# A change to a kernel

A Trainium2 kernel in Tile for eight cores. Each change is traced through the code before it is run; then its result is given, and at the end why.

## The inputs

From the reference program:

~~~python
D_MODEL = 1024
BATCH = 1
SEQ = 1024
DEPTH = 1
A_HEAD_DIM = 64
A_WIDTH = D_MODEL // 2
A_HEADS = A_WIDTH // A_HEAD_DIM
CHUNK = 128
B_HEAD_DIM = 64
B_WIDTH = D_MODEL // 2
B_HEADS = B_WIDTH // B_HEAD_DIM
DILATED_PATTERNS = ((128, 1), (512, 4), (2048, 16))
BAND_BLOCK = 128
MIX_WIDTH = A_WIDTH + B_WIDTH
IN_COLS = 2 * A_WIDTH + 3 * B_WIDTH
N_EXPERTS = 32
TOP_K = 4
D_EXPERT = D_MODEL
SWIGLU_ALPHA = 1.702
SWIGLU_LIMIT = 7.0
MOE_BLOCK = 128
DN_ALPHA = (2 * DEPTH) ** 0.25
DN_BETA = (8 * DEPTH) ** -0.25
LN_EPS = 1e-5
kernel_name = "hybrid_sgu_dilated_attn_moe_deepnorm"
_first_inputs = setup_float32
_narrow_inputs = setup_float32
~~~

The reference program's inputs, by name, type and shape, before any split over the cores:

~~~text
x: bfloat16 [1, 1024, 1024]
w_in: bfloat16 [1, 1024, 2560]
sgu_w: bfloat16 [1, 8, 128, 128]
sgu_b: bfloat16 [1, 8, 128]
sgu_ln_g: bfloat16 [1, 512]
sgu_ln_b: bfloat16 [1, 512]
mix_norm_g: bfloat16 [1, 1024]
w_out: bfloat16 [1, 1024, 1024]
ln1_g: bfloat16 [1, 1024]
ln1_b: bfloat16 [1, 1024]
w_router: bfloat16 [1, 1024, 32]
b_router: bfloat16 [1, 32]
w_gate: bfloat16 [1, 32, 1024, 1024]
b_gate: bfloat16 [1, 32, 1024]
w_up: bfloat16 [1, 32, 1024, 1024]
b_up: bfloat16 [1, 32, 1024]
w_down: bfloat16 [1, 32, 1024, 1024]
b_down: bfloat16 [1, 32, 1024]
ln2_g: bfloat16 [1, 1024]
ln2_b: bfloat16 [1, 1024]
~~~

## The kernel

This version passes the check below.

~~~python
import math
import concourse.bass as bass
import concourse.tile as tile
from concourse import mybir
from concourse.masks import make_identity
FP32 = mybir.dt.float32
BF16 = mybir.dt.bfloat16
FP16 = mybir.dt.float16
I32 = mybir.dt.int32
U32 = mybir.dt.uint32
ALU = mybir.AluOpType
ACTF = mybir.ActivationFunctionType
AX = mybir.AxisListType
MESH = ("core_a", "core_b", "hbm")
GROUP = [list(range(8))]
P = 128
D = 1024
NT = 8
HD = 64
NE = 4
CAP = 256
ALPHA = 2.0**0.25
EPS = 1e-5
def input_shard_spec():
    return {
        "sgu_w": (None, MESH, None, None),
        "sgu_b": (None, MESH, None),
        "sgu_ln_g": (None, MESH),
        "sgu_ln_b": (None, MESH),
        "w_gate": (None, MESH, None, None),
        "b_gate": (None, MESH, None),
        "w_up": (None, MESH, None, None),
        "b_up": (None, MESH, None),
        "w_down": (None, MESH, None, None),
        "b_down": (None, MESH, None),
    }
def exchange(tc, dst, src, **pattern):
    with tc.collective(replica_groups=GROUP, shared_outs=[dst], sems=1) as cc:
        (recv,) = cc.sems
        inc = cc.remote_dma_broadcast_einops(dst, src, remote_sem=recv, **pattern)
        cc.wait_inc(recv, inc, acquire=[dst])
def kernel(tc, ins, outs):
    nc = tc.nc
    pid = nc.partition_id()
    out = outs[0]
    x = ins["x"][0]
    w_in = ins["w_in"][0]
    MM = nc.tensor.matmul
    hall = nc.dram_tensor("hall", [NT * P, D], BF16)
    yacc = [nc.dram_tensor(f"yacc{i}", [NT * P + 2 * P, D // 2], BF16) for i in range(2)]
    def after(inst, other):
        tc.add_manual_dep(
            inst.ins, other.ins.name, mybir.DependencyInfo(mybir.DependencyClass.Sync, mybir.DependencyReason.DATA),
            reason="keeps the DMA engines free for what comes before",
        )
    with (
        tc.sbuf_pool(name="const", bufs=1) as cp,
        tc.sbuf_pool(name="wts", bufs=7) as wp,
        tc.manual_schedule(),
    ):
        xs = wp.tile([P, NT, D], BF16, name="xs", tag="w")
        ident = cp.tile([P, P], BF16, name="ident")
        ident16 = cp.tile([P, P], FP16, name="ident16")
        ones = cp.tile([P, P], BF16, name="ones")
        below = cp.tile([P, P], BF16, name="below")
        slots = cp.tile([P, CAP], BF16, name="slots")
        nhalf = cp.tile([P, 8], FP32, name="nhalf")
        zero = cp.tile([P, 256], BF16, name="zero")
        ln1g = cp.tile([P, D], BF16, name="ln1g")
        ln1b = cp.tile([P, D], BF16, name="ln1b")
        wr = cp.tile([P, 8, 32], BF16, name="wr")
        br = cp.tile([1, 32], BF16, name="br")
        cols = cp.tile([P, 105], FP32, name="cols")
        h32 = cp.tile([P, D], FP32, name="h32")
        mix = cp.tile([P, NT, 2, HD], BF16, name="mix")
        rcv = cp.tile([P, 2, NT, HD], BF16, name="rcv")
        hrow = cp.tile([P, D], BF16, name="hrow")
        gsend = cp.tile([P, NT, 2 * NE], BF16, name="gsend")
        gown = cp.tile([P, NT, 2 * NE], BF16, name="gown")
        info = cp.tile([P, NT, NE, 4], BF16, name="info")
        mask = cp.tile([P, NT, NE], BF16, name="mask")
        incl = [cp.tile([P, NT, NE], BF16, name=f"incl{i}") for i in range(3)]
        posm = cp.tile([P, NT, NE], FP32, name="posm")
        cnt_i = cp.tile([P, NE + 1], I32, name="cnt_i")
        gidx = cp.tile([P, NE, 2], I32, name="gidx")
        sidx = cp.tile([P, NE, 2], I32, name="sidx")
        sgate = cp.tile([P, NE, 2], FP32, name="sgate")
        dummy = cp.tile([P, 2], FP32, name="dummy")
        lst = cp.tile([P, 2, 4], FP32, name="lst")
        tok = cp.tile([P, 2], FP32, name="tok")
        bad = cp.tile([P, 2], FP32, name="bad")
        ohs = [cp.tile([P, CAP], BF16, name=f"oh{r}") for r in range(NT)]
        outTs = [cp.tile([P, 8, CAP], BF16, name=f"outT{i}") for i in range(2)]
        gus = [cp.tile([P, 3, CAP], BF16, name=f"gus{i}") for i in range(3)]
        def rsqrt(t, n):
            nc.gpsimd.tensor_tensor(t, t, nhalf[:, 0:n], ALU.pow)
        pieces = [(e, nm, q) for e in range(NE) for nm in ("w_gate", "w_up", "w_down") for q in range(8)]
        wtiles = {}
        issued = []
        def stream(n, hold=None):
            for _ in range(min(n, len(pieces))):
                e, nm, q = pieces.pop(0)
                if q == 0:
                    wtiles[nm, e] = wp.tile([P, 8, D], BF16, name=f"{nm}{e}", tag="w")
                i = nc.sync.dma_start(out=wtiles[nm, e][:, q, :], in_=ins[nm][0, e, q * P : (q + 1) * P, :])
                if hold is not None:
                    after(i, hold)
                if len(issued) >= 4:
                    after(i, issued[-4])
                issued.append(i)
        with tc.sbuf_pool(name="front", bufs=1) as fp:
            wi = fp.tile([P, 8, 320], BF16, name="wi")
            sw = fp.tile([P, P], BF16, name="sw")
            rows = fp.tile([105, P], BF16, name="rows")
            sg = fp.tile([P, HD], BF16, name="sg")
            sbeta = fp.tile([P, HD], BF16, name="sbeta")
            xown = fp.tile([P, D], BF16, name="xown")
            xT = fp.tile([P, 8, NT * P], BF16, name="xT")
            uv = fp.tile([P, NT, P], FP32, name="uv")
            va = fp.tile([P, NT, HD], BF16, name="va")
            vc = fp.tile([P, NT, HD], BF16, name="vc")
            vn = fp.tile([P, NT, HD], BF16, name="vn")
            qT = fp.tile([HD, NT * P], BF16, name="qT")
            kT = fp.tile([HD, NT * P], BF16, name="kT")
            wT = fp.tile([P, P], BF16, name="wT")
            hb = fp.tile([P, 1], FP32, name="hb")
            mv = fp.tile([P, NT, 2], FP32, name="mv")
            rs = fp.tile([P, NT], FP32, name="rs")
            strip = fp.tile([P, 8, P], FP16, name="strip")
            def load_x(n):
                nc.sync.dma_start(out=xs[:, n, :], in_=x[n * P : (n + 1) * P, :])
            def load_wi(j):
                off = (0, 512, 2048, 1024, 1536)[j]
                nc.sync.dma_start(
                    out=wi[:, :, j * 64 : (j + 1) * 64],
                    in_=w_in[:, bass.ds(pid * 64 + off, 64)].rearrange("(k p) c -> p k c", p=P),
                )
            for step in (0, "u", 1, "v", "a", 2, "q", "k", 3, 4, 5, 6, 7):
                if isinstance(step, int):
                    load_x(step)
                else:
                    load_wi("uvaqk".index(step))
            nc.sync.dma_start(out=sg[:], in_=ins["sgu_ln_g"][0].partition_broadcast(P))
            nc.sync.dma_start(out=sbeta[:], in_=ins["sgu_ln_b"][0].partition_broadcast(P))
            nc.sync.dma_start(out=sw[:], in_=ins["sgu_w"][0, 0])
            for j, nm in enumerate(("b_gate", "b_up", "b_down")):
                nc.sync.dma_start(
                    out=rows[j * 32 : j * 32 + 32, :], in_=ins[nm][0].rearrange("e (f p) -> (e f) p", p=P)
                )
            nc.sync.dma_start(out=rows[96:104, :], in_=ins["mix_norm_g"][0].rearrange("(k p) -> k p", p=P))
            nc.sync.dma_start(out=rows[104:105, :], in_=ins["sgu_b"][0])
            wo = wp.tile([P, 8, D], BF16, name="wo", tag="w")
            for q in range(8):
                nc.sync.dma_start(out=wo[:, q, :], in_=ins["w_out"][0, q * P : (q + 1) * P, :])
            nc.sync.dma_start(out=xown[:], in_=x[bass.ds(pid * P, P), :])
            for t, nm in ((ln1g, "ln1_g"), (ln1b, "ln1_b")):
                nc.sync.dma_start(out=t[:], in_=ins[nm][0].partition_broadcast(P))
            nc.sync.dma_start(out=wr[:], in_=ins["w_router"][0].rearrange("(k p) e -> p k e", p=P))
            nc.sync.dma_start(out=br[:], in_=ins["b_router"][:, :])
            stream(10)
            nc.vector.memset(zero[:], 0.0)
            warm = cp.tile([1, 8], FP32, name="warm")
            nc.scalar.activation(warm[:], zero[0:1, 0:8], ACTF.Exp)
            make_identity(nc, ident[:])
            with tc.sbuf_pool(name="maskp", bufs=1) as mp:
                dist = mp.tile([P, P], FP32, name="dist")
                nc.gpsimd.iota(
                    dist[:], pattern=[[-1, P]], base=0, channel_multiplier=1, allow_small_or_imprecise_dtypes=True
                )
                disti = mp.tile([P, P], I32, name="disti")
                nc.gpsimd.iota(disti[:], pattern=[[-1, P]], base=P, channel_multiplier=1)
                nc.vector.tensor_copy(ident16[:], ident[:])
                nc.vector.memset(nhalf[:], -0.5)
                modi = mp.tile([P, 2, P], I32, name="modi")
                m16 = mp.tile([P, P], FP32, name="m16")
                m4 = mp.tile([P, P], FP32, name="m4")
                for i, (m, t) in enumerate(((15, m16), (3, m4))):
                    nc.vector.tensor_scalar(modi[:, i, :], disti[:], m, None, ALU.bitwise_and)
                    nc.vector.tensor_scalar(t[:], modi[:, i, :], 0.0, None, ALU.is_equal)
                le = mp.tile([P, P], FP32, name="le")
                nc.vector.tensor_scalar(le[:], dist[:], 0.0, None, ALU.is_le)
                cnt = mp.tile([P, 5, P], FP16, name="cnt")
                tmp = mp.tile([P, P], FP32, name="tmp")
                nc.vector.tensor_copy(cnt[:, 0, :], m16[:])
                nc.vector.tensor_tensor(tmp[:], m4[:], le[:], ALU.mult)
                nc.vector.tensor_tensor(cnt[:, 1, :], tmp[:], m16[:], ALU.add)
                nc.vector.tensor_tensor(cnt[:, 2, :], m4[:], m16[:], ALU.add)
                nc.vector.tensor_tensor(cnt[:, 3, :], cnt[:, 2, :], le[:], ALU.add)
                nc.vector.tensor_scalar(tmp[:], dist[:], 0.0, None, ALU.is_ge)
                nc.vector.scalar_tensor_tensor(cnt[:, 4, :], cnt[:, 2, :], 1.0, tmp[:], ALU.add, ALU.mult)
                lw = mp.tile([P, 5, P], FP16, name="lw")
                lt = mp.tile([P, 5, P], FP16, name="lt")
                nc.vector.tensor_scalar(lw[:], cnt[:], 0.0, -30000.0, ALU.is_equal, ALU.mult)
                for c in (2.0, 3.0):
                    nc.vector.tensor_scalar(lt[:], cnt[:], c, math.log(c), ALU.is_equal, ALU.mult)
                    nc.vector.tensor_tensor(lw[:], lw[:], lt[:], ALU.add)
                nc.gpsimd.tensor_copy(strip[:, 3:5, :], lw[:, 1:3, :])
                nc.gpsimd.tensor_copy(strip[:, 5:8, :], lw[:, 2:5, :])
                nc.gpsimd.tensor_copy(strip[:, 0:3, :], lw[:, 0:1, :].to_broadcast([P, 3, P]))
            with (
                tc.sbuf_pool(name="fwork", bufs=2) as fw,
                tc.psum_pool(name="pst", bufs=2) as pst,
                tc.psum_pool(name="pso", bufs=2) as pso,
            ):
                keep = {}
                pool = {}
                def spin(t, n):
                    for _ in range(n):
                        MM(t, zero[:, 0:P], zero[:], start=True, stop=True)
                def flip(n):
                    tp = (pso if n % 2 else pst).tile([P, 8, P], BF16, name="tp", tag="o" if n % 2 else "tp")
                    for k in range(8):
                        nc.tensor.transpose(tp[:, k, :], xs[:, n, k * P : (k + 1) * P], ident[:])
                    if n in (1, 3):
                        nc.scalar.copy(xT[:, :, n * P : (n + 1) * P], tp[:])
                    else:
                        nc.vector.tensor_copy(xT[:, :, n * P : (n + 1) * P], tp[:])
                def project(g):
                    c0 = g * 256
                    pu = pool["u"].tile([P, 512], FP32, name="pu", tag="pu", bufs=3)
                    pq = pst.tile([P, 512], FP32, name="pq", tag="tp")
                    if g > 1:
                        spin(pq[:, 256:512], 4)
                    for t in range(2):
                        for k in range(8):
                            MM(
                                pu[:, t * 192 : t * 192 + 192], xT[:, k, c0 + t * P : c0 + t * P + P], wi[:, k, 0:192],
                                start=k == 0, stop=k == 7,
                            )
                    keep["pu", g] = pu[:, 0:384].rearrange("p (t c) -> p t c", t=2)
                    gelu_a(g)
                    for k in range(8):
                        MM(pq[:, 0:256], wi[:, k, 192:320], xT[:, k, c0 : c0 + 256], start=k == 0, stop=k == 7)
                    nc.scalar.mul(qT[:, c0 : c0 + 256], pq[0:HD, 0:256], HD**-0.5)
                    nc.scalar.copy(kT[:, c0 : c0 + 256], pq[HD:P, 0:256])
                def gelu_a(g):
                    pu = keep["pu", g]
                    sq = fw.tile([P, 2, P], FP32, name="sq")
                    nc.scalar.activation(sq[:], pu[:, :, 0:P], ACTF.Square)
                    nc.gpsimd.tensor_scalar(sq[:], sq[:], 0.044715, 1.0, ALU.mult, ALU.add)
                    nc.scalar.copy(va[:, 2 * g : 2 * g + 2, :], pu[:, :, P:192])
                    keep["sq", g] = sq
                def gelu_b(g):
                    th = fw.tile([P, 2, P], FP32, name="th")
                    nc.vector.tensor_tensor(th[:], keep["sq", g][:], keep["pu", g][:, :, 0:P], ALU.mult)
                    nc.scalar.activation(th[:], th[:], ACTF.Tanh, scale=math.sqrt(2.0 / math.pi))
                    keep["th", g] = th
                def gelu_c(g):
                    nc.vector.scalar_tensor_tensor(
                        uv[:, 2 * g : 2 * g + 2, :], keep["th", g][:], 1.0, keep["pu", g][:, :, 0:P], ALU.add, ALU.mult
                    )
                    for n in (2 * g, 2 * g + 1):
                        st = fw.tile([P, 6], FP32, name="st", bufs=4)
                        nc.vector.bn_stats(st[:], uv[:, n, HD:P])
                        nc.vector.bn_aggr(mv[:, n, :], st[:])
                def scores(i):
                    nk = (i + 1) * P
                    s = pool["s"].tile([P, 512 if i < 4 else NT * P], FP32, name="s", tag="s", bufs=1 if i < 4 else 2)
                    for c0 in range(0, nk, 512):
                        w = min(512, nk - c0)
                        MM(s[:, c0 : c0 + w], qT[:, i * P : (i + 1) * P], kT[:, c0 : c0 + w], start=True, stop=False)
                        b0 = 7 - i + c0 // P
                        MM(s[:, c0 : c0 + w], ident16[:], strip[:, b0 : b0 + w // P, :], start=False, stop=True)
                    nm = fw.tile([P, 1], FP32, name="nm", bufs=4)
                    nc.vector.tensor_reduce(nm[:], s[:, 0:nk], AX.X, ALU.max, negate=True)
                    pr = fw.tile([P, NT * P], BF16, name="pr", bufs=3)
                    l = fw.tile([P, 1], FP32, name="l", bufs=4)
                    nc.scalar.activation(pr[:, 0:nk], s[:, 0:nk], ACTF.Exp, bias=nm[:], accum_out=l[:])
                    keep["p", i] = pr, l
                def weigh_a(i):
                    pr, l = keep["p", i]
                    pt = pst.tile([P, NT, P], BF16, name="pt", tag="tp")
                    ptb = fw.tile([P, NT, P], BF16, name="ptb", bufs=3)
                    for j in range(i + 1):
                        nc.tensor.transpose(pt[:, j, :], pr[:, j * P : (j + 1) * P], ident[:])
                    if i in (3, 5, 7):
                        nc.scalar.copy(ptb[:, 0 : i + 1, :], pt[:, 0 : i + 1, :])
                    else:
                        nc.vector.tensor_copy(ptb[:, 0 : i + 1, :], pt[:, 0 : i + 1, :])
                    keep["pt", i] = ptb
                def weigh_b(i):
                    ptb = keep["pt", i]
                    o = pso.tile([P, 512], FP32, name="o", tag="o")
                    spin(o[:, 256:512], 4)
                    for j in range(i + 1):
                        MM(o[:, 0:HD], ptb[:, j, :], va[:, j, :], start=j == 0, stop=j == i)
                    rl = fw.tile([P, 1], FP32, name="rl", bufs=4)
                    nc.vector.reciprocal(rl[:], keep["p", i][1][:])
                    nc.vector.tensor_scalar(mix[:, i, 1, :], o[:, 0:HD], rl[:], None, ALU.mult)
                def gate_prep():
                    tps = pst.tile([P, 8, P], BF16, name="tps", tag="tp")
                    nc.tensor.transpose(tps[:, 0, :], sw[:], ident[:])
                    nc.tensor.transpose(tps[:, 1, 0:105], rows[:], ident[0:105, 0:105])
                    nc.scalar.mul(wT[:], tps[:, 0, :], 0.5)
                    nc.scalar.copy(cols[:], tps[:, 1, 0:105])
                    nc.gpsimd.tensor_scalar(cols[:, 32:64], cols[:, 32:64], 1.0, None, ALU.add)
                    nc.gpsimd.affine_select(
                        out=wT[:], in_=wT[:], compare_op=ALU.is_ge, fill=0.0, base=0, pattern=[[1, P]],
                        channel_multiplier=-1,
                    )
                    nc.gpsimd.tensor_scalar(hb[:], cols[:, 104:105], 0.5, None, ALU.mult)
                def gate_norm():
                    bc = lambda t: t.unsqueeze(2).to_broadcast([P, NT, HD])
                    nc.gpsimd.tensor_tensor(uv[:, :, HD:P], uv[:, :, HD:P], bc(mv[:, :, 0]), ALU.subtract)
                    nc.gpsimd.tensor_scalar(rs[:], mv[:, :, 1], 4.0 * EPS, None, ALU.add)
                    rsqrt(rs[:], 8)
                    nc.gpsimd.tensor_tensor(vc[:], uv[:, :, HD:P], bc(rs[:]), ALU.mult)
                def gate():
                    bc = lambda t: t[:].unsqueeze(1).to_broadcast([P, NT, HD])
                    nc.vector.tensor_tensor(vc[:], vc[:], bc(sg), ALU.mult)
                    nc.vector.tensor_tensor(vn[:], vc[:], bc(sbeta), ALU.add)
                    pg = pso.tile([P, 512], FP32, name="pg", tag="o")
                    MM(pg[:], wT[:], vn[:], start=True, stop=True)
                    nc.vector.scalar_tensor_tensor(
                        mix[:, :, 0, :], pg[:].rearrange("p (n c) -> p n c", n=NT), hb[:], uv[:, :, 0:HD], ALU.add, ALU.mult
                    )
                with tc.psum_pool(name="ps1", bufs=2) as ps1:
                    pool["s"] = pool["u"] = ps1
                    idle = ps1.tile([P, 512], FP32, name="idle", tag="pu", bufs=3)
                    spin(idle[:, 0:256], 24)
                    flip(0)
                    flip(1)
                    flip(2)
                    project(0)
                    flip(3)
                    gelu_b(0)
                    flip(4)
                    project(1)
                    gelu_c(0)
                    flip(5)
                    gelu_b(1)
                    scores(0)
                    flip(6)
                    project(2)
                    gelu_c(1)
                    flip(7)
                    gelu_b(2)
                    scores(1)
                    weigh_a(0)
                    project(3)
                    gelu_c(2)
                    nc.vector.tensor_scalar(h32[:], xown[:], ALPHA, None, ALU.mult)
                    weigh_b(0)
                    gelu_b(3)
                    weigh_a(1)
                    scores(2)
                    weigh_b(1)
                    gelu_c(3)
                    weigh_a(2)
                    scores(3)
                    gate_norm()
                    gate_prep()
                with tc.psum_pool(name="pss", bufs=2) as pss:
                    pool["s"] = pss
                    scores(7)
                    weigh_b(2)
                    weigh_a(3)
                    scores(6)
                    weigh_b(3)
                    weigh_a(7)
                    scores(5)
                    gate()
                    weigh_b(7)
                    weigh_a(6)
                    scores(4)
                    weigh_b(6)
                    weigh_a(5)
                    weigh_b(5)
                    weigh_a(4)
                    weigh_b(4)
                    idle = pso.tile([P, 512], FP32, name="idle2", tag="o")
                    spin(idle[:, 0:256], 10)
            nc.gpsimd.memset(ones[:], 1.0)
            nc.gpsimd.memset(below[:], -1.0)
            nc.gpsimd.affine_select(
                out=below[:], in_=below[:], compare_op=ALU.is_ge, fill=0.0, base=0, pattern=[[-1, P]],
                channel_multiplier=1,
            )
            nc.gpsimd.iota(
                slots[:], pattern=[[1, CAP]], base=0, channel_multiplier=0, allow_small_or_imprecise_dtypes=True
            )
            nc.gpsimd.iota(
                info[:, :, :, 0], pattern=[[0, NT], [0, NE]], base=1, channel_multiplier=1,
                allow_small_or_imprecise_dtypes=True,
            )
            nc.gpsimd.iota(
                info[:, :, :, 1], pattern=[[1, NT], [0, NE]], base=0, channel_multiplier=0,
                allow_small_or_imprecise_dtypes=True,
            )
            nc.gpsimd.iota(
                dummy[:], pattern=[[P, 2]], base=NT * P, channel_multiplier=1, allow_small_or_imprecise_dtypes=True
            )
            exchange(tc, rcv[:], mix[:], rearrange="R p S a f -> S p a R f")
        with (
            tc.sbuf_pool(name="tok", bufs=1) as fp,
            tc.psum_pool(name="ps3", bufs=1) as pp,
        ):
            junk = fp.tile([P, NT, HD], BF16, name="junk")
            junk2 = fp.tile([P, NT, HD], BF16, name="junk2")
            ss = fp.tile([P, 2], FP32, name="ss")
            rr = fp.tile([P, 2], FP32, name="rr")
            mxT = fp.tile([P, NT, P], BF16, name="mxT")
            tp = pp.tile([P, 8, P], BF16, name="tp3")
            for k in range(8):
                j = k % 4
                nc.tensor.transpose(tp[:, k, :], rcv[:, k // 4, 2 * j : 2 * j + 2, :], ident[:])
            gain = cols[:, 96:104].unsqueeze(2).to_broadcast([P, 8, P])
            nc.scalar.activation(junk[:], rcv[:, 0], ACTF.Square, accum_out=ss[:, 0:1])
            nc.vector.tensor_tensor(mxT[:, 0:4, :], tp[:, 0:4, :], gain[:, 0:4, :], ALU.mult)
            got_mix = nc.vector.scalar_tensor_tensor(
                junk2[:], rcv[:, 1], 1.0, rcv[:, 1], ALU.mult, ALU.mult, accum_out=ss[:, 1:2]
            )
            for k in range(4, 8):
                nc.scalar.mul(mxT[:, k, :], tp[:, k, :], cols[:, 96 + k : 97 + k])
            nc.gpsimd.tensor_scalar(rr[:], ss[:], 1.0 / 512, EPS, ALU.mult, ALU.add)
            rsqrt(rr[:], 2)
            for t in gus + outTs:
                nc.gpsimd.memset(t[:], 0.0)
            stream(15, got_mix)
            st = fp.tile([P, 2, 6], FP32, name="st1")
            for hf in range(2):
                sl = slice(hf * 512, hf * 512 + 512)
                for part in range(2):
                    pm = pp.tile([P, 512], FP32, name=f"pm{hf}{part}")
                    for k in range(4):
                        MM(pm[:], mxT[:, part * 4 + k, :], wo[:, part * 4 + k, sl], start=k == 0, stop=k == 3)
                    nc.vector.scalar_tensor_tensor(
                        h32[:, sl], pm[:], rr[:, part : part + 1], h32[:, sl], ALU.mult, ALU.add
                    )
                nc.vector.bn_stats(st[:, hf, :], h32[:, sl])
            mv = fp.tile([P, 2], FP32, name="mv1")
            rs = fp.tile([P, 1], FP32, name="rs1")
            nc.vector.bn_aggr(mv[:], st[:])
            nc.gpsimd.tensor_scalar(rs[:], mv[:, 1:2], EPS, None, ALU.add)
            rsqrt(rs[:], 1)
            hlo = fp.tile([P, D], BF16, name="hlo")
            hT = [fp.tile([P, 8, P], BF16, name=f"hT{i}") for i in range(2)]
            tph = [pp.tile([P, 8, P], BF16, name=f"tph{i}") for i in range(2)]
            halves = [slice(0, 512), slice(512, 1024)]
            for sl in halves:
                nc.vector.scalar_tensor_tensor(h32[:, sl], h32[:, sl], mv[:, 0:1], ln1g[:, sl], ALU.subtract, ALU.mult)
            for sl in halves:
                nc.vector.scalar_tensor_tensor(h32[:, sl], h32[:, sl], rs[:], ln1b[:, sl], ALU.mult, ALU.add)
                nc.scalar.copy(hrow[:, sl], h32[:, sl])
            for hf, sl in enumerate(halves):
                nc.vector.tensor_tensor(hlo[:, sl], h32[:, sl], hrow[:, sl], ALU.subtract)
            for hf in range(2):
                ks = slice(hf * 4, hf * 4 + 4)
                for half, src in enumerate((hrow, hlo)):
                    for k in range(hf * 4, hf * 4 + 4):
                        nc.tensor.transpose(tph[half][:, k, :], src[:, k * P : (k + 1) * P], ident[:])
                nc.scalar.copy(hT[0][:, ks, :], tph[0][:, ks, :])
                nc.vector.tensor_copy(hT[1][:, ks, :], tph[1][:, ks, :])
            pl = pp.tile([P, 32], FP32, name="pl")
            MM(pl[:], ones[0:1, :], br[:], start=True, stop=False)
            for k in range(8):
                for half in range(2):
                    MM(pl[:], hT[half][:, k, :], wr[:, k, :], start=False, stop=half == 1 and k == 7)
            m8 = fp.tile([P, 8], FP32, name="m8")
            nc.vector.max(m8[:], pl[:])
            nmx = fp.tile([P, 1], FP32, name="nmx")
            nc.vector.tensor_scalar(nmx[:], m8[:, 0:1], -1.0, None, ALU.mult)
            ex = fp.tile([P, 32], FP32, name="ex")
            nc.scalar.activation(ex[:], pl[:], ACTF.Exp, bias=nmx[:])
            nc.scalar.activation(warm[:], ex[0:1, 0:8], ACTF.Sigmoid)
            gs = fp.tile([P, 1], FP32, name="gs")
            ge = fp.tile([P, 32], FP32, name="ge")
            nc.vector.scalar_tensor_tensor(ge[:], pl[:], m8[:, 3:4], ex[:], ALU.is_ge, ALU.mult, accum_out=gs[:])
            gr = fp.tile([P, 1], FP32, name="gr")
            nc.vector.reciprocal(gr[:], gs[:])
            hg = gsend[:].rearrange("p s (e j) -> p (s e) j", j=2)
            nc.vector.tensor_scalar(hg[:, :, 0], ge[:], gr[:], None, ALU.mult)
            nc.vector.scalar_tensor_tensor(hg[:, :, 1], ge[:], gr[:], hg[:, :, 0], ALU.mult, ALU.subtract)
            with tc.collective(
                replica_groups=GROUP, shared_outs=[hall[:, 0:512], gown[:], hall[:, 512:1024]], sems=3
            ) as cc:
                sems = cc.sems
                pat = "R p f -> S (R p) f"
                inc0 = cc.remote_dma_broadcast_einops(hall[:, 0:512], hrow[:, 0:512], remote_sem=sems[0], repeat=pat)
                inc1 = cc.remote_dma_broadcast_einops(
                    gown[:], gsend[:], remote_sem=sems[1], rearrange="R p S f -> S p R f"
                )
                inc2 = cc.remote_dma_broadcast_einops(
                    hall[:, 512:1024], hrow[:, 512:1024], remote_sem=sems[2], repeat=pat
                )
                cc.wait_inc(sems[1], inc1, acquire=[gown[:]])
                cc.wait_inc(sems[0], inc0, acquire=[hall[:, 0:512]])
                cc.wait_inc(sems[2], inc2, acquire=[hall[:, 512:1024]])
        with (
            tc.sbuf_pool(name="moe", bufs=1) as ep,
            tc.sbuf_pool(name="mwork", bufs=2) as ew,
            tc.psum_pool(name="psm", bufs=1) as pp,
        ):
            nc.vector.tensor_scalar(mask[:], gown[:, :, 0::2], 0.0, None, ALU.is_gt)
            prev = mask
            for st, nxt in zip((1, 2, 4), incl):
                nc.vector.tensor_copy(nxt[:, 0:st, :], prev[:, 0:st, :])
                nc.vector.tensor_tensor(nxt[:, st:, :], prev[:, st:, :], prev[:, : NT - st, :], ALU.add)
                prev = nxt
            pos = pp.tile([P, NT, NE], FP32, name="pos", tag="aux", bufs=1)
            MM(pos[:], below[:], mask[:], start=True, stop=False)
            MM(pos[:], ones[:], prev[:], start=False, stop=True)
            nc.vector.tensor_copy(info[:, :, :, 2:4], gown[:].rearrange("p r (e j) -> p r e j", j=2))
            nc.vector.scalar_tensor_tensor(posm[:], pos[:], 1.0, mask[:], ALU.add, ALU.mult)
            nc.vector.tensor_scalar(posm[:], posm[:], -1.0, None, ALU.add)
            def mark(e):
                for r in range(NT):
                    nc.vector.tensor_scalar(ohs[r][:], slots[:], posm[:, r, e : e + 1], None, ALU.is_equal)
            def find(values, to_read, to_add, gate):
                pls = pp.tile([P, 2, 4], FP32, name="pls", tag="aux", bufs=1)
                for b in range(2):
                    for r in range(NT):
                        MM(
                            pls[:, b, :], ohs[r][:, b * P : (b + 1) * P], values(r), start=r == 0, stop=r == NT - 1,
                        )
                nc.vector.tensor_copy(lst[:], pls[:])
                nc.vector.scalar_tensor_tensor(tok[:], lst[:, :, 1], 128.0, lst[:, :, 0], ALU.mult, ALU.add)
                nc.vector.tensor_scalar(to_read, tok[:], -1.0, 0.0, ALU.add, ALU.max)
                nc.vector.tensor_scalar(bad[:], tok[:], 0.0, None, ALU.is_equal)
                nc.vector.scalar_tensor_tensor(bad[:], dummy[:], 1.0, bad[:], ALU.add, ALU.mult)
                nc.vector.scalar_tensor_tensor(to_add, tok[:], -1.0, bad[:], ALU.add, ALU.add)
                nc.vector.tensor_tensor(gate, lst[:, :, 2], lst[:, :, 3], ALU.add)
            def place(e):
                find(lambda r: info[:, r, e, :], gidx[:, e, :], sidx[:, e, :], sgate[:, e, :])
            xg, xt, gathered = {}, {}, {}
            def gather(e):
                for b in range(2):
                    xg[e, b] = ew.tile([P, D], BF16, name="xg", tag="xg", bufs=4)
                    gathered[e] = nc.gpsimd.indirect_dma_start(
                        out=xg[e, b][:], out_offset=None, in_=hall[:, :],
                        in_offset=bass.IndirectOffsetOnAxis(ap=gidx[:, e, b : b + 1], axis=0),
                    )
            def turn(e):
                xt[e] = ew.tile([P, 8, CAP], BF16, name="xt", tag="xt")
                for b in range(2):
                    tp = pp.tile([P, 8, P], BF16, name="tpe", tag="tpe", bufs=2)
                    for k in range(8):
                        nc.tensor.transpose(tp[:, k, :], xg[e, b][:, k * P : (k + 1) * P], ident[:])
                    sl = slice(b * P, b * P + P)
                    if b:
                        nc.scalar.copy(xt[e][:, :, sl], tp[:])
                    else:
                        nc.vector.tensor_copy(xt[e][:, :, sl], tp[:])
            mark(0)
            place(0)
            pcnt = pp.tile([P, NE], FP32, name="pcnt", tag="aux", bufs=1)
            MM(pcnt[:], ones[:], incl[-1][:, NT - 1, :], start=True, stop=True)
            nc.vector.tensor_scalar(cnt_i[:, 0:NE], pcnt[:], 1.0, float(CAP), ALU.max, ALU.min)
            nc.vector.tensor_reduce(cnt_i[:, NE : NE + 1], pcnt[:], AX.X, ALU.max)
            gather(0)
            shapes = {}
            longest = nc.values_load(cnt_i[0:1, NE : NE + 1], min_val=0, max_val=NT * P)
            for eng in (nc.tensor, nc.scalar, nc.vector):
                for e in range(NE):
                    v = eng.value_load(cnt_i[0:1, e : e + 1], min_val=1, max_val=CAP)
                    sr = eng.shape_register(e)
                    eng.move_shape([sr], [[(1, v), (1, 1), (1, 1), (1, 1)]])
                    shapes[eng.engine, e] = sr
            def dyn(ap, eng, e):
                return ap.shape_from_register(shapes[eng.engine, e])
            stream(12, gathered[0])
            for ya in yacc:
                for r in range(5):
                    i = nc.sync.dma_start(
                        out=ya[r * 2 * P : (r + 1) * 2 * P, :].rearrange("(p t) (a c) -> p (t a) c", t=2, c=256),
                        in_=zero[:].unsqueeze(1).to_broadcast([P, 4, 256]),
                    )
                    after(i, issued[-4])
                    issued.append(i)
            stream(1000)
            ln2g = ep.tile([P, D], BF16, name="ln2g")
            ln2b = ep.tile([P, D], BF16, name="ln2b")
            for t, nm in ((ln2g, "ln2_g"), (ln2b, "ln2_b")):
                nc.sync.dma_start(out=t[:], in_=ins[nm][0].partition_broadcast(P))
            turn(0)
            acts = [ep.tile([P, 8, CAP], BF16, name=f"act{i}") for i in range(2)]
            def send(outT, hf, gate, to_add):
                sent = []
                for b in range(2):
                    tp = pp.tile([P, 4, P], BF16, name="tpo", tag="tpe", bufs=2)
                    for k in range(4):
                        nc.tensor.transpose(tp[:, k, :], outT[:, hf * 4 + k, b * P : (b + 1) * P], ident[:])
                    ob = ew.tile([P, 512], BF16, name="ob", tag="ob", bufs=4)
                    src = tp[:].rearrange("p a b -> p (a b)")
                    if b:
                        nc.scalar.mul(ob[:], src, gate[:, b : b + 1])
                    else:
                        nc.vector.tensor_scalar(ob[:], src, gate[:, b : b + 1], None, ALU.mult)
                    sent.append(
                        nc.gpsimd.indirect_dma_start(
                            out=yacc[hf][:, :], out_offset=bass.IndirectOffsetOnAxis(ap=to_add[:, b : b + 1], axis=0),
                            in_=ob[:], in_offset=None, compute_op=ALU.add,
                        )
                    )
                tc.declare_no_dep(sent[1].ins, sent[0].ins, reason="two blocks of an expert hold different tokens")
            def give(e, hf):
                send(outTs[e % 2], hf, sgate[:, e, :], sidx[:, e, :])
            def swiglu_a(e, f, pgu):
                g, u, sgm = (gus[f % 3][:, i, :] for i in range(3))
                nc.vector.tensor_scalar(
                    dyn(g, nc.vector, e), dyn(pgu[:, 0, :], nc.vector, e), cols[:, e * 8 + f : e * 8 + f + 1], 7.0,
                    ALU.add, ALU.min,
                )
                nc.scalar.activation(
                    dyn(u, nc.scalar, e), dyn(pgu[:, 1, :], nc.scalar, e), ACTF.Identity,
                    bias=cols[:, 32 + e * 8 + f : 33 + e * 8 + f],
                )
                nc.scalar.activation(dyn(sgm, nc.scalar, e), dyn(g, nc.scalar, e), ACTF.Sigmoid, scale=1.702)
            def swiglu_b(e, f):
                g, u, sgm = (gus[f % 3][:, i, :] for i in range(3))
                nc.vector.tensor_scalar(dyn(u, nc.vector, e), dyn(u, nc.vector, e), 8.0, -6.0, ALU.min, ALU.max)
                nc.vector.tensor_tensor(g, g, sgm, ALU.mult)
                nc.vector.tensor_tensor(acts[e % 2][:, f, :], u, g, ALU.mult)
            for e in range(NE):
                act, outT = acts[e % 2], outTs[e % 2]
                for f in range(8):
                    pgu = pp.tile([P, 2, CAP], FP32, name="pgu", tag="pgu", bufs=3)
                    for j, nm in enumerate(("w_gate", "w_up")):
                        w = wtiles[nm, e]
                        for k in range(8):
                            MM(
                                dyn(pgu[:, j, :], nc.tensor, e), w[:, k, f * P : (f + 1) * P],
                                dyn(xt[e][:, k, :], nc.tensor, e), start=k == 0, stop=k == 7,
                            )
                    swiglu_a(e, f, pgu)
                    if f:
                        swiglu_b(e, f - 1)
                    if f == 0 and e > 0:
                        give(e - 1, 1)
                    if f == 2 and e + 1 < NE:
                        mark(e + 1)
                    if f == 5 and e + 1 < NE:
                        place(e + 1)
                        gather(e + 1)
                swiglu_b(e, 7)
                if e + 1 < NE:
                    turn(e + 1)
                for d in range(8):
                    po = pp.tile([P, CAP], FP32, name="po", tag="po", bufs=2)
                    w = wtiles["w_down", e]
                    for k in range(8):
                        MM(
                            dyn(po[:], nc.tensor, e), w[:, k, d * P : (d + 1) * P], dyn(act[:, k, :], nc.tensor, e),
                            start=k == 0, stop=k == 7,
                        )
                    nc.scalar.activation(
                        dyn(outT[:, d, :], nc.scalar, e), dyn(po[:], nc.scalar, e), ACTF.Identity,
                        bias=cols[:, 64 + e * 8 + d : 65 + e * 8 + d],
                    )
                    if d == 4:
                        give(e, 0)
            give(NE - 1, 1)
            with tc.If(longest > CAP), tc.For_i(0, NE) as e:
                colw = ep.tile([P, 24], FP32, name="colw")
                posw = ep.tile([P, NT], FP32, name="posw")
                infow = ep.tile([P, NT, 4], BF16, name="infow")
                for j in range(3):
                    nc.vector.tensor_copy(colw[:, j * 8 : j * 8 + 8], cols[:, bass.ds(e * 8 + j * 32, 8)])
                nc.vector.tensor_copy(posw[:], posm[:, :, bass.ds(e, 1)].rearrange("p r o -> p (r o)"))
                nc.vector.tensor_copy(infow[:], info[:, :, bass.ds(e, 1), :].rearrange("p r o c -> p r (o c)"))
                ww = []
                for nm in ("w_gate", "w_up", "w_down"):
                    w = wp.tile([P, 8, D], BF16, name=f"{nm}_again", tag="w")
                    nc.sync.dma_start(
                        out=w[:], in_=ins[nm][0, bass.ds(e, 1)].rearrange("o (k p) c -> p (o k) c", p=P)
                    )
                    ww.append(w)
                with tc.For_i(1, NT * P // CAP):
                    gw = ep.tile([P, 2], I32, name="gw")
                    sw_ = ep.tile([P, 2], I32, name="sw_")
                    fw_ = ep.tile([P, 2], FP32, name="fw_")
                    nc.vector.tensor_scalar(posw[:], posw[:], float(CAP), None, ALU.subtract)
                    for r in range(NT):
                        nc.vector.tensor_scalar(ohs[r][:], slots[:], posw[:, r : r + 1], None, ALU.is_equal)
                    find(lambda r: infow[:, r, :], gw[:], sw_[:], fw_[:])
                    xw = ew.tile([P, 8, CAP], BF16, name="xw", tag="xt")
                    for b in range(2):
                        xr = ew.tile([P, D], BF16, name="xr", tag="xg", bufs=4)
                        nc.gpsimd.indirect_dma_start(
                            out=xr[:], out_offset=None, in_=hall[:, :],
                            in_offset=bass.IndirectOffsetOnAxis(ap=gw[:, b : b + 1], axis=0),
                        )
                        tp = pp.tile([P, 8, P], BF16, name="tpw", tag="tpe", bufs=2)
                        for k in range(8):
                            nc.tensor.transpose(tp[:, k, :], xr[:, k * P : (k + 1) * P], ident[:])
                        nc.vector.tensor_copy(xw[:, :, b * P : (b + 1) * P], tp[:])
                    act, outT = acts[0], outTs[0]
                    for f in range(8):
                        pgu = pp.tile([P, 2, CAP], FP32, name="pgw", tag="pgu", bufs=3)
                        for j in range(2):
                            for k in range(8):
                                MM(pgu[:, j, :], ww[j][:, k, f * P : (f + 1) * P], xw[:, k, :], start=k == 0, stop=k == 7)
                        g, u, sgm = (gus[f % 3][:, i, :] for i in range(3))
                        nc.vector.tensor_scalar(g, pgu[:, 0, :], colw[:, f : f + 1], 7.0, ALU.add, ALU.min)
                        nc.scalar.activation(u, pgu[:, 1, :], ACTF.Identity, bias=colw[:, 8 + f : 9 + f])
                        nc.scalar.activation(sgm, g, ACTF.Sigmoid, scale=1.702)
                        nc.vector.tensor_scalar(u, u, 8.0, -6.0, ALU.min, ALU.max)
                        nc.vector.tensor_tensor(g, g, sgm, ALU.mult)
                        nc.vector.tensor_tensor(act[:, f, :], u, g, ALU.mult)
                    for d in range(8):
                        po = pp.tile([P, CAP], FP32, name="pw", tag="po", bufs=2)
                        for k in range(8):
                            MM(po[:], ww[2][:, k, d * P : (d + 1) * P], act[:, k, :], start=k == 0, stop=k == 7)
                        nc.scalar.activation(outT[:, d, :], po[:], ACTF.Identity, bias=colw[:, 16 + d : 17 + d])
                    for hf in range(2):
                        send(outT, hf, fw_[:], sw_[:])
            ypc = wp.tile([P, 2, 8, 512], BF16, name="ypc", tag="w")
            z = ep.tile([P, D], FP32, name="z")
            st = ep.tile([P, 2, 6], FP32, name="st2")
            mv = ep.tile([P, 2], FP32, name="mv2")
            rs = ep.tile([P, 1], FP32, name="rs2")
            with tc.collective(replica_groups=GROUP, shared_outs=[ypc[:, 0], ypc[:, 1]], sems=2) as cc:
                sems = cc.sems
                incs = [
                    cc.remote_dma_broadcast_einops(
                        ypc[:, hf], yacc[hf][0 : NT * P, :], remote_sem=sems[hf], rearrange="R (S p) d -> S p R d"
                    )
                    for hf in range(2)
                ]
                for hf in range(2):
                    cc.wait_inc(sems[hf], incs[hf], acquire=[ypc[:, hf]])
            for hf, sl in enumerate(halves):
                py = pp.tile([P, 2, CAP], FP32, name="py", tag="pgu", bufs=3)
                py = py[:].rearrange("p a c -> p (a c)")
                for r in range(NT):
                    MM(py, ident[:], ypc[:, hf, r, :], start=r == 0, stop=r == NT - 1)
                nc.vector.scalar_tensor_tensor(z[:, sl], h32[:, sl], ALPHA, py, ALU.mult, ALU.add)
                nc.vector.bn_stats(st[:, hf, :], z[:, sl])
            nc.vector.bn_aggr(mv[:], st[:])
            nc.gpsimd.tensor_scalar(rs[:], mv[:, 1:2], EPS, None, ALU.add)
            rsqrt(rs[:], 1)
            fin = ep.tile([P, D], BF16, name="fin")
            for sl in halves:
                nc.vector.scalar_tensor_tensor(z[:, sl], z[:, sl], mv[:, 0:1], ln2g[:, sl], ALU.subtract, ALU.mult)
            for sl in halves:
                nc.vector.scalar_tensor_tensor(fin[:, sl], z[:, sl], rs[:], ln2b[:, sl], ALU.mult, ALU.add)
            full = wp.tile([P, NT, D], BF16, name="full", tag="w")
            exchange(tc, full[:], fin[:], repeat="R p f -> S p R f")
            nc.sync.dma_start(out=out[0].rearrange("(r p) d -> p r d", p=P), in_=full[:])
~~~

## The check

Each version is built for the chip and then run in the instruction-level simulator with its race detector on. The run must end, and the outputs must be finite and agree with the reference within bounds. A version can fail by a data race, a semaphore race, a deadlock, NaN or inf, wrong values, a read of memory that it has not written, or a refusal by the build. The simulator fills memory that was never written with NaN and refuses most reads of bytes that still belong to an earlier tile. Tile gives a tile its slot at its first write; tiles of one tag take their slots in the order in which the code first writes them, while other ready work may be reordered; a deadlock over slots is found when the kernel is built. The race detector takes semaphore waits and drains, with what follows from them, as order. Queue order serves between TensorE's matmuls and transposes, except in the row-tile case below; on another engine it does not order a compute instruction's write after an earlier compute instruction's read, whatever the distance. It also counts as data races, when nothing orders them, two engines on one PSUM bank and 32-partition quadrant, reads included; two matmuls from different row tiles of one tiling mode into one bank and quadrant; and two Pool instructions in which different Q7 cores both read or both write the same 16 partitions, the cores being counted from each operand's start partition. A wait on an engine's compute instruction covers its earlier compute instructions. Most reads of SBUF or PSUM bytes last written under another tensor's name are refused, padding included.

## Change 1, to the kernel above

~~~diff
--- before.py
+++ after.py
@@ -108,6 +108,16 @@
                 if len(issued) >= 4:
                     after(i, issued[-4])
                 issued.append(i)
+        def clear():
+            for ya in yacc:
+                for r in range(5):
+                    i = nc.sync.dma_start(
+                        out=ya[r * 2 * P : (r + 1) * 2 * P, :].rearrange("(p t) (a c) -> p (t a) c", t=2, c=256),
+                        in_=zero[:].unsqueeze(1).to_broadcast([P, 4, 256]),
+                    )
+                    if len(issued) >= 4:
+                        after(i, issued[-4])
+                    issued.append(i)
         with tc.sbuf_pool(name="front", bufs=1) as fp:
             wi = fp.tile([P, 8, 320], BF16, name="wi")
             sw = fp.tile([P, P], BF16, name="sw")
@@ -157,7 +167,8 @@
                 nc.sync.dma_start(out=t[:], in_=ins[nm][0].partition_broadcast(P))
             nc.sync.dma_start(out=wr[:], in_=ins["w_router"][0].rearrange("(k p) e -> p k e", p=P))
             nc.sync.dma_start(out=br[:], in_=ins["b_router"][:, :])
-            stream(10)
+            clear()
+            stream(18)
             nc.vector.memset(zero[:], 0.0)
             warm = cp.tile([1, 8], FP32, name="warm")
             nc.scalar.activation(warm[:], zero[0:1, 0:8], ACTF.Exp)
@@ -238,6 +249,8 @@
                     sq = fw.tile([P, 2, P], FP32, name="sq")
                     nc.scalar.activation(sq[:], pu[:, :, 0:P], ACTF.Square)
                     nc.gpsimd.tensor_scalar(sq[:], sq[:], 0.044715, 1.0, ALU.mult, ALU.add)
+                    for t in (outTs[0:1], outTs[1:2], gus[0:2], gus[2:3])[g]:
+                        nc.gpsimd.memset(t[:], 0.0)
                     nc.scalar.copy(va[:, 2 * g : 2 * g + 2, :], pu[:, :, P:192])
                     keep["sq", g] = sq
                 def gelu_b(g):
@@ -414,8 +427,6 @@
                 nc.scalar.mul(mxT[:, k, :], tp[:, k, :], cols[:, 96 + k : 97 + k])
             nc.gpsimd.tensor_scalar(rr[:], ss[:], 1.0 / 512, EPS, ALU.mult, ALU.add)
             rsqrt(rr[:], 2)
-            for t in gus + outTs:
-                nc.gpsimd.memset(t[:], 0.0)
             stream(15, got_mix)
             st = fp.tile([P, 2, 6], FP32, name="st1")
             for hf in range(2):
@@ -503,8 +514,8 @@
             nc.vector.tensor_copy(info[:, :, :, 2:4], gown[:].rearrange("p r (e j) -> p r e j", j=2))
             nc.vector.scalar_tensor_tensor(posm[:], pos[:], 1.0, mask[:], ALU.add, ALU.mult)
             nc.vector.tensor_scalar(posm[:], posm[:], -1.0, None, ALU.add)
-            def mark(e):
-                for r in range(NT):
+            def mark(e, tiles=range(NT)):
+                for r in tiles:
                     nc.vector.tensor_scalar(ohs[r][:], slots[:], posm[:, r, e : e + 1], None, ALU.is_equal)
             def find(values, to_read, to_add, gate):
                 pls = pp.tile([P, 2, 4], FP32, name="pls", tag="aux", bufs=1)
@@ -548,6 +559,12 @@
             nc.vector.tensor_scalar(cnt_i[:, 0:NE], pcnt[:], 1.0, float(CAP), ALU.max, ALU.min)
             nc.vector.tensor_reduce(cnt_i[:, NE : NE + 1], pcnt[:], AX.X, ALU.max)
             gather(0)
+            mark(1)
+            place(1)
+            gather(1)
+            idle = pp.tile([P, CAP], FP32, name="idle3", tag="po", bufs=2)
+            for _ in range(24):
+                MM(idle[:], zero[:, 0:P], zero[:], start=True, stop=True)
             shapes = {}
             longest = nc.values_load(cnt_i[0:1, NE : NE + 1], min_val=0, max_val=NT * P)
             for eng in (nc.tensor, nc.scalar, nc.vector):
@@ -559,14 +576,6 @@
             def dyn(ap, eng, e):
                 return ap.shape_from_register(shapes[eng.engine, e])
             stream(12, gathered[0])
-            for ya in yacc:
-                for r in range(5):
-                    i = nc.sync.dma_start(
-                        out=ya[r * 2 * P : (r + 1) * 2 * P, :].rearrange("(p t) (a c) -> p (t a) c", t=2, c=256),
-                        in_=zero[:].unsqueeze(1).to_broadcast([P, 4, 256]),
-                    )
-                    after(i, issued[-4])
-                    issued.append(i)
             stream(1000)
             ln2g = ep.tile([P, D], BF16, name="ln2g")
             ln2b = ep.tile([P, D], BF16, name="ln2b")
@@ -627,9 +636,7 @@
                         swiglu_b(e, f - 1)
                     if f == 0 and e > 0:
                         give(e - 1, 1)
-                    if f == 2 and e + 1 < NE:
-                        mark(e + 1)
-                    if f == 5 and e + 1 < NE:
+                    if f == 1 and 0 < e < NE - 1:
                         place(e + 1)
                         gather(e + 1)
                 swiglu_b(e, 7)
@@ -647,6 +654,8 @@
                         dyn(outT[:, d, :], nc.scalar, e), dyn(po[:], nc.scalar, e), ACTF.Identity,
                         bias=cols[:, 64 + e * 8 + d : 65 + e * 8 + d],
                     )
+                    if e + 2 < NE:
+                        mark(e + 2, [d])
                     if d == 4:
                         give(e, 0)
             give(NE - 1, 1)
~~~

### Trace

1. The hunks, in the diff's order.
 - New helper `clear()`: ten DMAs on `nc.sync` read `zero[:]` (SBUF, pool `const`) and write `yacc[0]` and `yacc[1]` in DRAM. It appends to `issued`.
 - `stream(10)` becomes `clear()` followed by `stream(18)`, touching tag `w` (bufs=7) and the list `pieces`.
 - `gelu_a(g)` gains Pool memsets of `outTs` and `gus`; the same memsets leave the token phase.
 - `mark` takes a list of tiles, touching `ohs`.
 - `mark(1)`, `place(1)`, `gather(1)` and 24 matmuls into `idle3` (tag `po`) come after `gather(0)`, touching tags `aux`, `xg`, `po`.
 - The old clearing loop after `stream(12, gathered[0])` is removed.
 - The triggers in the expert loop move: `place`/`gather` to `f == 1` with `0 < e < NE - 1`, and `mark(e + 2, [d])` into the `d` loop.

2. `clear()`, its indices. Each `yacc` has 1024 + 256 = 1280 rows of 512. Trips r = 0, 2 and 4 cover rows 0..255, 512..767 and 1024..1279, so five trips cover all 1280. Each destination is `(p t) (a c) -> p (t a) c` with t=2, c=256, a=2, giving [128, 4, 256]. The source is `zero[:].unsqueeze(1).to_broadcast([P, 4, 256])`, the same shape. A repeated source is legal for a DMA, and the Trainium skill's DMA page asks only that the destination name each element once. It does.

3. `clear()`, its chain. `issued` starts empty, so the first four DMAs take no manual edge because of `if len(issued) >= 4`. The fifth waits on `issued[-4]`, the second. No index error arises, and `stream(18)` continues the list from length 10. The edges point backwards only, so they close without a cycle.

4. `clear()`, its operand. Who writes `zero` before these reads? The allocation is `zero = cp.tile([P, 256], BF16, name="zero")`, which writes nothing. The only write is `nc.vector.memset(zero[:], 0.0)`. In the changed text the order is:
 - `nc.sync.dma_start(out=br[:], ...)`
 - `clear()`
 - `stream(18)`
 - `nc.vector.memset(zero[:], 0.0)`

 The ten reads are therefore traced before the only write. In the version before, the clearing loop stood in the `moe` section, long after the memset, so its read followed that write.

5. Could the dependency tracker still order the memset first? Dependencies are taken from the access history in the order the code issues them. A read followed by a write gives a write-after-read edge: the memset waits for the ten DMAs. No read-after-write edge from memset to DMA exists, since at the time of the read the history of `zero` holds no write. The manual edges in `clear()` link DMAs to DMAs only. So the order is not a race that may fall well; the DMAs are required to run before the memset. `const` has bufs=1 and the name `zero` is used once, so no earlier tile of that name supplies bytes. The first instance, r = 0 of `yacc[0]`, reads 128 × 256 elements that nothing has written, and a tile takes its slot only at its first write.

6. What follows if the read is let through? The simulator's fill is NaN, so all of `yacc` would hold NaN. `send` adds into it with `compute_op=ALU.add`, the final exchange moves rows 0..1023 into `ypc`, and `z` would be NaN. The removed loop was the only other clearing of `yacc`, so nothing later repairs it. The fault of step 4 is met before this consequence.

7. `stream(18)`, tag `w`. First writes go `xs`, `wo`, then `w_gate0` (pieces 0–7), `w_up0` (8–15), `w_down0` (16–17): five tiles. `stream(15)` reaches piece 32, adding `w_gate1` and one piece of `w_up1`: seven tiles, all slots. `stream(12)` reaches piece 44; `w_down1` starts at piece 40 and takes the slot of `xs`, last read by `flip(7)` long before. `w_gate2`, later under `stream(1000)`, can take that of `wo`, whose last read is in the token phase. No slot cycle appears.

8. Pool memsets. Trip g=0 clears `outTs[0]`, g=1 `outTs[1]`, g=2 `gus[0]` and `gus[1]`, g=3 `gus[2]`; `project` is called for 0, 1, 2, 3, so all five are written. They are SBUF targets, legal for Pool. Their first readers are `swiglu_b` and `send`, far later. Each memset has no input, and its output is different storage from `sq`. This closes.

9. Early `mark(1)`, `place(1)`. `mark(0)` writes `ohs`, `place(0)` reads them on TensorE, and `mark(1)` rewrites them after those tracked reads. Tag `aux` is used in the order `pos`, `pls`, `pcnt`, `pls`; `pcnt` is read by the `tensor_scalar` and the `tensor_reduce` before the second `pls` is written. `lst`, `tok`, `bad` are rewritten by VectorE after VectorE reads, with tracked dependencies. `gather(1)` takes slots 3 and 4 of `xg`, bufs=4. `idle3` is 256 fp32 columns, half a bank, on `po`; PSUM is aux 1 + tpe 2 + pgu 3 + po 2 = 8 banks, unchanged. Closed.

10. Moved triggers. At e=0, `mark(2, [d])` for d = 0..7 fills all eight `ohs`; at e=1, f=1, `place(2)` reads them. At e=1 `mark(3, [d])` follows, and e=2, f=1 runs `place(3)`. At e=2, `e + 2 < NE` is 4 < 4, false; at e=3 neither fires. Each expert is marked and placed once. `gather(2)` at e=1 reuses the `xg` slots of expert 0, read by `turn(0)`; `turn(2)` follows in e=1, before its `d` loop. The schedule matches.

11. Weighing. The expert pipeline, slots and memsets hold. The one fault is certain on every schedule: `clear()` reads `zero` before `nc.vector.memset(zero[:], 0.0)`, and the only edge between them makes the memset later. The forecast is a refused or flagged read of never-written memory. NaN reaching the output is the next consequence, and the less likely label.

Verdict before the run: it reads memory that it has not written, or goes out of bounds (chance of passing: 3 in 100).

### Result

The version read memory that it had not written, or went out of bounds.

~~~text
concourse.bass_interp.WorkerFailure: Worker process crashed during simulation: 1 (exit code 1), 2 (exit code 1), 3 (exit code 1), 4 (exit code 1), 5 (exit code 1), 6 (exit code 1), 7 (exit code 1), 8 (exit code 1)
Worker 1 raised RuntimeError: Attempt to read data for sbuf tensor zero_116 (id: 13) accessed memory that's uninitialized
(The other workers' errors are in this exception's `raised`, and on stderr.)
~~~

## Trying a fix

Step 4 found this fault: Worker 1's `zero_116` (id: 13) is the tile `zero`, and "uninitialized" describes its reads by `clear()`. All eight workers exited with code 1. The memset must precede `clear()` in the text, so that Tile records a read after a write.

~~~diff
--- before.py
+++ after.py
@@ -168,7 +168,7 @@
             nc.sync.dma_start(out=wr[:], in_=ins["w_router"][0].rearrange("(k p) e -> p k e", p=P))
             nc.sync.dma_start(out=br[:], in_=ins["b_router"][:, :])
+            nc.vector.memset(zero[:], 0.0)
             clear()
             stream(18)
-            nc.vector.memset(zero[:], 0.0)
             warm = cp.tile([1, 8], FP32, name="warm")
             nc.scalar.activation(warm[:], zero[0:1, 0:8], ACTF.Exp)
~~~

With the memset traced first, all ten clearing DMAs wait for it. It has no input and is the first VectorE instruction, so no cycle arises. The ten DMAs still come before the accumulating sends. The remaining risk is a second fault hidden by the first, in the early `gather(1)`, the `idle3` matmuls or the earlier weight pieces; steps 7 to 10 hold, which makes that unlikely. Chance of passing: 90 in 100.

The patched version passed the check.

The run confirms that the order of memset and `clear()` was the fault; the patched version was not run on a chip. The patch cures it, giving up no part of the change and adding only the order that the data needs. Any line after the allocation of `zero` and before `clear()` would do. The forecast's "steps 7 to 10 hold" is too wide: step 8 names `swiglu_b` as first reader of `gus`, but the Sigmoid in `swiglu_a` reads `g` first, though only the columns that `swiglu_a` has just written; the cleared columns beyond them are first read by `swiglu_b`. The early `gather(1)` and `idle3` were not tested alone.

## Why change 1 failed

The deciding rule is the check's: a DMA's read of SBUF bytes never written is refused. Tile takes its edges from the access history in traced order, so a later write supplies nothing to an earlier read. Before the change the clearing loop stood after `stream(12, gathered[0])`, long past the memset.

A chip would be harmed (not run): `yacc` would start from whatever SBUF held, and `compute_op=ALU.add` adds onto it before the sum for `z`.

The trace in hindsight. The forecast was right, by the true cause. Step 4 decided it by setting `clear()` beside the only memset of `zero`; step 5 rightly made it certain rather than a race.

Step 3 is false: "The fifth waits on `issued[-4]`, the second." When the fifth is issued the list holds four entries, so `issued[-4]` is the first. The conclusion that the edges point backwards stands. Step 8's slip over the first reader of `gus` leaves its conclusion standing too: the memsets come far earlier than `swiglu_a`.

The patched version keeps every hunk, moves only the memset, and passes, which supports the conclusions of steps 7 to 10 together, not one by one. Step 6's NaN path was not run, and what it calls the final exchange is the last collective but one: `exchange(tc, full[:], fin[:], repeat="R p f -> S p R f")` follows the one into `ypc`.

To carry over. When a change moves a DMA or any other reader earlier in a Tile kernel, find the writes of the bytes that it reads and check that they are still traced before the moved read; a later write only becomes a write that waits for that read.
